# Memory cross-attention moved from plain fp32 matmuls to split float32r (high and low part) operands, with new buffer placement and semaphores

A Trainium2 kernel in raw Bass, reviewed for correctness before it was run.

## The reference

~~~python
import jax, jax.numpy as jnp
from jax import lax
import numpy as np
D_MODEL = 1024
BATCH = 1
SEQ = 512
DEPTH = 1
D_MIX = D_MODEL
CONV_CH = D_MIX // 2
CONV_K = 31
SB_HEADS = 8
SB_HEAD_DIM = (D_MIX - CONV_CH) // SB_HEADS
SB_WIDTH = SB_HEADS * SB_HEAD_DIM
BLOCK_Q = 128
MEM_LEN = 256
MEM_HEADS = 4
MEM_HEAD_DIM = D_MODEL // MEM_HEADS
D_FF = ((8 * D_MODEL // 3 + 127) // 128) * 128
FFN_K = 3
IN_WIDTH = 2 * CONV_CH + 3 * SB_WIDTH
DEEPNORM_ALPHA = (2.0 * DEPTH) ** 0.25
DEEPNORM_BETA = (8.0 * DEPTH) ** -0.25
LN_EPS = 1e-5
kernel_name = "hybrid_conformer_stickbreak_deepnorm_trunk"
def layer_norm(x, g, b):
    xf = x.astype(jnp.float32)
    mu = jnp.mean(xf, axis=-1, keepdims=True)
    var = jnp.mean(jnp.square(xf - mu), axis=-1, keepdims=True)
    y = (xf - mu) * lax.rsqrt(var + LN_EPS)
    return (y * g.astype(jnp.float32) + b.astype(jnp.float32)).astype(x.dtype)
def causal_dwconv(x, w, b):
    k = w.shape[0]
    y = lax.conv_general_dilated(
        x, w[:, None, :].astype(x.dtype), window_strides=(1,), padding=[(k - 1, 0)],
        dimension_numbers=('NWC', 'WIO', 'NWC'), feature_group_count=x.shape[-1])
    return y + b
def stick_breaking_attention(q, k, v):
    bsz, seq, nh, dh = q.shape
    nb = seq // BLOCK_Q
    scale = dh ** -0.5
    qf = q.astype(jnp.float32).transpose(0, 2, 1, 3)
    kf = k.astype(jnp.float32).transpose(0, 2, 1, 3)
    vf = v.astype(jnp.float32).transpose(0, 2, 1, 3)
    q_blocks = qf.reshape(bsz, nh, nb, BLOCK_Q, dh).transpose(2, 0, 1, 3, 4)
    key_pos = jnp.arange(seq)
    def one_block(args):
        q_blk, blk = args
        q_pos = blk * BLOCK_Q + jnp.arange(BLOCK_Q)
        visible = key_pos[None, :] < q_pos[:, None]
        z = jnp.einsum('bhqd,bhkd->bhqk', q_blk, kf) * scale
        log_keep = jnp.where(visible, jax.nn.log_sigmoid(-z), 0.0)
        later = lax.cumsum(log_keep, axis=3, reverse=True) - log_keep
        a = jnp.where(visible, jnp.exp(jax.nn.log_sigmoid(z) + later), 0.0)
        return jnp.einsum('bhqk,bhkd->bhqd', a, vf)
    out = lax.map(one_block, (q_blocks, jnp.arange(nb)))
    out = out.transpose(1, 0, 3, 2, 4).reshape(bsz, seq, nh * dh)
    return out.astype(q.dtype)
def hybrid_mixer(h, w_in, conv_w, conv_b, conv_ln_g, conv_ln_b, w_out):
    bsz, seq, _ = h.shape
    proj = h @ w_in
    glu_a, glu_g, q, k, v = jnp.split(
        proj, [CONV_CH, 2 * CONV_CH, 2 * CONV_CH + SB_WIDTH, 2 * CONV_CH + 2 * SB_WIDTH], axis=-1)
    u = glu_a * jax.nn.sigmoid(glu_g)
    u = causal_dwconv(u, conv_w, conv_b)
    u = jax.nn.silu(layer_norm(u, conv_ln_g, conv_ln_b))
    heads = lambda t: t.reshape(bsz, seq, SB_HEADS, SB_HEAD_DIM)
    a = stick_breaking_attention(heads(q), heads(k), heads(v))
    return jnp.concatenate([u, a], axis=-1) @ w_out
def memory_cross_attention(h, mem, wq, wk, wv, wo):
    bsz, seq, _ = h.shape
    q = (h @ wq).reshape(bsz, seq, MEM_HEADS, MEM_HEAD_DIM).astype(jnp.float32)
    k = (mem @ wk).reshape(bsz, -1, MEM_HEADS, MEM_HEAD_DIM).astype(jnp.float32)
    v = (mem @ wv).reshape(bsz, -1, MEM_HEADS, MEM_HEAD_DIM).astype(jnp.float32)
    s = jnp.einsum('bqhd,bmhd->bhqm', q, k) * (MEM_HEAD_DIM ** -0.5)
    p = jax.nn.softmax(s, axis=-1)
    o = jnp.einsum('bhqm,bmhd->bqhd', p, v).reshape(bsz, seq, D_MODEL).astype(h.dtype)
    return o @ wo
def conv_gated_ffn(h, w_up, conv_w, conv_b, w_down):
    up = causal_dwconv(h @ w_up, conv_w, conv_b)
    val, gate = jnp.split(up, 2, axis=-1)
    return (jax.nn.silu(gate) * val) @ w_down
def setup_inputs(seed: int = 0) -> dict:
    key = jax.random.key(seed)
    ks = jax.random.split(key, 32)
    nrm = lambda k, shape, s: jax.random.normal(k, shape, jnp.float32) * s
    gain = lambda k, n: 1.0 + 0.05 * jax.random.normal(k, (DEPTH, n), jnp.float32)
    bias = lambda k, n: 0.01 * jax.random.normal(k, (DEPTH, n), jnp.float32)
    col = jnp.arange(IN_WIDTH)
    v_scale = jnp.where(col >= 2 * CONV_CH + 2 * SB_WIDTH, DEEPNORM_BETA, 1.0).astype(jnp.float32)
    w_in = nrm(ks[2], (DEPTH, D_MODEL, IN_WIDTH), D_MODEL ** -0.5) * v_scale
    return {
        "x": nrm(ks[0], (BATCH, SEQ, D_MODEL), 1.0),
        "mem": nrm(ks[1], (BATCH, MEM_LEN, D_MODEL), 1.0),
        "w_in": w_in,
        "conv_w": nrm(ks[3], (DEPTH, CONV_K, CONV_CH), CONV_K ** -0.5),
        "conv_b": bias(ks[4], CONV_CH),
        "conv_ln_g": gain(ks[5], CONV_CH),
        "conv_ln_b": bias(ks[6], CONV_CH),
        "w_out": nrm(ks[7], (DEPTH, D_MIX, D_MODEL), D_MIX ** -0.5 * DEEPNORM_BETA),
        "ln1_g": gain(ks[8], D_MODEL),
        "ln1_b": bias(ks[9], D_MODEL),
        "mem_wq": nrm(ks[10], (DEPTH, D_MODEL, D_MODEL), D_MODEL ** -0.5),
        "mem_wk": nrm(ks[11], (DEPTH, D_MODEL, D_MODEL), D_MODEL ** -0.5),
        "mem_wv": nrm(ks[12], (DEPTH, D_MODEL, D_MODEL), D_MODEL ** -0.5 * DEEPNORM_BETA),
        "mem_wo": nrm(ks[13], (DEPTH, D_MODEL, D_MODEL), D_MODEL ** -0.5 * DEEPNORM_BETA),
        "ln2_g": gain(ks[14], D_MODEL),
        "ln2_b": bias(ks[15], D_MODEL),
        "ffn_up": nrm(ks[16], (DEPTH, D_MODEL, 2 * D_FF), D_MODEL ** -0.5),
        "ffn_conv_w": nrm(ks[17], (DEPTH, FFN_K, 2 * D_FF), FFN_K ** -0.5),
        "ffn_conv_b": bias(ks[18], 2 * D_FF),
        "ffn_down": nrm(ks[19], (DEPTH, D_FF, D_MODEL), D_FF ** -0.5 * DEEPNORM_BETA),
        "ln3_g": gain(ks[20], D_MODEL),
        "ln3_b": bias(ks[21], D_MODEL),
    }
def reference(x, mem, w_in, conv_w, conv_b, conv_ln_g, conv_ln_b, w_out, ln1_g, ln1_b,
              mem_wq, mem_wk, mem_wv, mem_wo, ln2_g, ln2_b,
              ffn_up, ffn_conv_w, ffn_conv_b, ffn_down, ln3_g, ln3_b):
    for l in range(DEPTH):
        mix = hybrid_mixer(x, w_in[l], conv_w[l], conv_b[l], conv_ln_g[l], conv_ln_b[l], w_out[l])
        x = layer_norm(DEEPNORM_ALPHA * x + mix, ln1_g[l], ln1_b[l])
        cross = memory_cross_attention(x, mem, mem_wq[l], mem_wk[l], mem_wv[l], mem_wo[l])
        x = layer_norm(DEEPNORM_ALPHA * x + cross, ln2_g[l], ln2_b[l])
        ffn = conv_gated_ffn(x, ffn_up[l], ffn_conv_w[l], ffn_conv_b[l], ffn_down[l])
        x = layer_norm(DEEPNORM_ALPHA * x + ffn, ln3_g[l], ln3_b[l])
    return x
_drawn_inputs = setup_inputs
def setup_inputs(seed=0):
    import zlib
    import numpy as np
    out = dict(_drawn_inputs(seed))
    spreads = {}
    factors = {'conv_b': 8.0,
     'conv_ln_g': 4.317,
     'conv_ln_b': 31.294,
     'ln1_b': 5.465,
     'ln2_b': 5.506,
     'ffn_conv_b': 8.0,
     'ln3_b': 5.509}
    for name, (base, spread) in spreads.items():
        noise = np.random.default_rng([zlib.crc32(name.encode()), seed]).standard_normal(out[name].shape)
        drawn = base * np.exp(spread * noise) if base else spread * noise
        out[name] = __import__('jax').numpy.asarray(drawn.astype(out[name].dtype))
    for name, factor in factors.items():
        out[name] = (out[name] * factor).astype(out[name].dtype)
    return out
~~~

## The kernel before

This version passed the check below.

Parts that the change does not touch are left out, as marked.

~~~python
from contextlib import ExitStack
import concourse.bass as bass
from concourse import mybir
F32 = mybir.dt.float32
F32R = mybir.dt.float32r
U8 = mybir.dt.uint8
ALU = mybir.AluOpType
ACT = mybir.ActivationFunctionType
AX = mybir.AxisListType
P = 128
CLAMP = 40.0
NEG = -1.0e30
def decoder_layer(nc, x, mem, w_in, conv_w, conv_b, conv_ln_g, conv_ln_b, w_out, ln1_g, ln1_b,
                  mem_wq, mem_wk, mem_wv, mem_wo, ln2_g, ln2_b,
                  ffn_up, ffn_conv_w, ffn_conv_b, ffn_down, ln3_g, ln3_b, out):
    _, SEQ, D = x.shape
    MEM = mem.shape[1]
    CONV_K, CH = conv_w.shape[1], conv_w.shape[2]
    FK, FF2 = ffn_conv_w.shape[1], ffn_conv_w.shape[2]
    FF = FF2 // 2
    HEADS, HD = 8, (D - CH) // 8
    MHEADS = 4
    MHD = D // MHEADS
    ALPHA = 2.0 ** 0.25
    EPS = 1e-5
    KT = D // P
    TT = SEQ // P
    MT = MEM // P
    CT = CH // P
    FT = FF // P
    H = D // 2
    QOFF, KOFF, VOFF = 2 * CH, 2 * CH + HEADS * HD, 2 * CH + 2 * HEADS * HD
    PAD = CONV_K - 1
    UP = SEQ + PAD
    RING = 4
    AHEAD = RING - 1
    UW = KT * P
# ... lines 38 to 44 left out
    U_QK = len(units)
    units += [t_unit(w_in, QOFF + i * P) for i in range(2 * HEADS * HD // P)]
    U_V = len(units)
    units += [tok_unit(w_in, r, VOFF) for r in range(KT // 2)]
    U_MK = len(units)
# ... lines 50 to 52 left out
    U_OUT = len(units)
# ... lines 54 to 56 left out
    U_MQ = len(units)
    units += [t_unit(mem_wq, i * P) for i in range(KT)]
    U_MO = len(units)
    units += [tok_unit(mem_wo, r, hf * H) for hf in range(2) for r in range(KT // 2)]
    U_UP = len(units)
    units += [None] * (2 * FT)
    U_DN = len(units)
    units += [tok_unit(ffn_down, r, hf * H) for hf in range(2) for r in range(FT // 2)]
    NU = len(units)
    DN_HALF = FT // 2
    Q_UP = U_UP // RING
    assert U_UP % RING == 0 and FT % 2 == 0
    with ExitStack() as ctx:
        def sem(name):
            return ctx.enter_context(nc.semaphore(name))
        SLAB = 207 * 1024
        SB0 = nc.lookup_mloc(ctx.enter_context(nc.sbuf_tensor("slab", [P, SLAB], U8))).addr
# ... lines 74 to 111 left out
        KB = 1024
# ... lines 113 to 127 left out
        lp_rows = place("lp_rows", [4 * KT, P], at=reg + 31 * KB)
        negtri = place("negtri", [P, P], at=reg + 44 * KB)
        negone = place("negone", [P, P], at=reg + 45 * KB)
        hide = place("hide", [P, P], at=reg + 46 * KB)
        sig = place("sig", [P, SEQ], at=reg + 40 * KB)
        crstd = place("crstd", [P, SEQ], at=reg + 40 * KB)
        SW = 1280
        E = [place(f"E{i}", [P, SW], at=xt_at + 5 * KB * i) for i in range(2)]
        sp_lo = [place(f"sp_lo{i}", [P, SW], F32R, at=xt_at + 5 * KB * i) for i in range(2)]
        sp_hi = [place(f"sp_hi{i}", [P, SW], F32R, at=xt_at + 5 * KB * (2 + i)) for i in range(2)]
        A = [place(f"A{i}", [P, SW], at=xt_at + 5 * KB * (4 + i)) for i in range(2)]
        xaff = [place(f"xaff{i}", [P, 4, P], at=reg + (80 + 2 * i) * KB) for i in range(2)]
        mvtok = place("mvtok", [P, MT, D], at=reg)
        mqT = place("mqT", [P, KT, SEQ], at=reg + 8 * KB)
        pr = [place(f"pr{i}", [P, TT, MEM], at=reg + (56 + 4 * i) * KB) for i in range(2)]
        prT = [place(f"prT{i}", [P, MT, SEQ], at=reg + (64 + 4 * i) * KB) for i in range(2)]
        g_hi = place("g_hi", [P, FT, SEQ], F32R, at=reg)
        g_lo = place("g_lo", [P, FT, SEQ], F32R, at=reg + 4 * FT * SEQ)
        f0 = reg + 8 * FT * SEQ
        yv = [place(f"yv{i}", [P, SEQ], at=f0 + 2 * KB * i) for i in range(2)]
        yg = [place(f"yg{i}", [P, SEQ], at=f0 + 2 * KB * (2 + i)) for i in range(2)]
        bank = [ctx.enter_context(nc.psum_tensor(f"bank{i}", [P, SEQ], F32)) for i in range(8)]
        pA = bank[0:2]
        pT = bank[2:6]
        pX = bank[6:8]
        x_loaded = [sem(f"x_loaded{t}") for t in range(TT)]
        mem_loaded = sem("mem_loaded")
        rows_loaded = sem("rows_loaded")
# ... lines 156 to 166 left out
        z_done, clamp_made, exp_made, ln_made = sem("z_done"), sem("clamp_made"), sem("exp_made"), sem("ln_made")
        sp_made, sphi_made, splo_made = sem("sp_made"), sem("sphi_made"), sem("splo_made")
        s_done, a_made = sem("s_done"), sem("a_made")
        pv_done, pv_hi, pv_lo = sem("pv_done"), sem("pv_hi"), sem("pv_lo")
        cmean_done, ccent_made, csq_made = sem("cmean_done"), sem("ccent_made"), sem("csq_made")
        cvar_done, cln_made, crstd_made = sem("cvar_done"), sem("cln_made"), sem("crstd_made")
        cnorm_made, cact_made, chi_made, clo_made = sem("cnorm_made"), sem("cact_made"), sem("chi_made"), sem("clo_made")
        cve_made = sem("cve_made")
        tok_done, tok_read = sem("tok_done"), sem("tok_read")
        st_made, ag_made, ve_made, lv_made, rs_made = sem("st_made"), sem("ag_made"), sem("ve_made"), sem("lv_made"), sem("rs_made")
        gain_made, ln_made2 = sem("gain_made"), sem("ln_done")
        norm_made, aff_made, aff1_made = sem("norm_made"), sem("aff_made"), sem("aff1_made")
        mv_read = sem("mv_read")
        cs_done, cmax_made, cexp_made = sem("cs_done"), sem("cmax_made"), sem("cexp_made")
        crec_made, cp_made = sem("crec_made"), sem("cprob_made")
        ct_done, ct_read0, ct_read1 = sem("ct_done"), sem("ct_read0"), sem("ct_read1")
        co_done, co_hi, co_lo = sem("co_done"), sem("co_hi"), sem("co_lo")
        yv_made, yg_made = sem("yv_made"), sem("yg_made")
        tv1, tg1, tv2, tg2 = sem("tapv1"), sem("tapg1"), sem("tapv2"), sem("tapg2")
        silu_made, gm_made, ghi_made, glo_made = sem("silu_made"), sem("gm_made"), sem("ghi_made"), sem("glo_made")
        stored = sem("stored")
        LATE = 2
        J_QK, J_MK, J_MQ = 0, 2 * TT, 2 * TT + KT
        TILE_BANK = [0, 1] * TT + [0, 1] * ((KT - LATE) // 2) + [1] * LATE + [0, 1] * (KT // 2)
        H_MEAN, H_SQUARE, H_VAR, H_RSTD, H_SILU, H_PARTS = 2, 3, 4, 5, 6, 7
        def tiles_before(j, b):
            return TILE_BANK[:j].count(b)
        G_MEM, G_LN1, G_LN2 = 2 * TT, 2 * TT + 2 * MT, 4 * TT + 2 * MT
# ... lines 195 to 200 left out
        SEG = {0: (0, 0, 0), 1: (1, 0, 512), 3: (1, 384, 896), 2: (2, 0, 1024)}
        BANKW = [(0, 512), (512, 512), (1024, 256)]
        def zbank(h, b):
            return (pT[0], pT[1], pX[0])[b] if h % 2 == 0 else (pT[2], pT[3], pX[1])[b]
        HALF_END = [U_OUT + RING, U_OUT + 2 * RING, U_MO + RING, U_MO + 2 * RING, U_DN + DN_HALF, U_DN + 2 * DN_HALF]
# ... lines 206 to 274 left out
        def _(act):
            def convert_in(q, s):
                act.wait_ge(raw_loaded[s], 16 * (q + 1))
                if not isinstance(q, int) or q:
                    act.wait_ge(unit_used, RING * (q - 1) + s + 1)
                nc.scalar.copy(w_hi[s][:, :], w_raw[s][:, :]).then_inc(hi_made, 1)
            def convert(u):
                if u < NU:
                    convert_in(u // RING, u % RING)
            def turn_hi(g, dst, t):
                act.wait_ge(tr_done, g + 1)
                nc.scalar.copy(dst[:, 4 * (g % 2):4 * (g % 2) + 4, t * P:(t + 1) * P],
                               turn_bank(g)[:, :].rearrange("p (k n) -> p k n", k=4)).then_inc(tr_hi, 1)
            def tile(u, j, dst, scale=1.0):
                act.wait_ge(unit_used, u + 1)
                n = dst.shape[1]
                b = TILE_BANK[j]
                nc.scalar.activation(dst, pA[b][:, 0:n], ACT.Copy, scale=scale).then_inc(tile_read[b], 1)
            nc.scalar.preload_act_table_set("sigmoid_and_others")
            for t in range(TT):
# ... lines 295 to 300 left out
            for c in range(CT):
                convert(2 * c + AHEAD)
                act.wait_ge(unit_used, 2 * c + 1)
                if c:
                    act.wait_ge(u_made, c)
                nc.scalar.activation(sig[:, :], pA[0][:, :], ACT.Sigmoid).then_inc(sig_made, 1)
                if c == 0:
                    act.wait_ge(rows_turned, 1)
                    nc.scalar.copy(cw[:, :, :], pT[0][:, 0:CT * CONV_K].rearrange("p (c k) -> p c k", c=CT)).then_inc(params_ready, 1)
                    nc.scalar.copy(cp[:, :], pT[1][:, 0:3 * CT]).then_inc(params_ready, 1)
                    nc.scalar.copy(lp[:, :, :], pT[1][:, P:P + 4 * KT].rearrange("p (i k) -> p i k", i=4)).then_inc(params_ready, 1)
                    nc.scalar.copy(fp[:, :, :], pT[2][:, 0:(FK + 1) * 2 * FT].rearrange("p (k c) -> p k c", k=FK + 1)).then_inc(params_ready, 1)
                convert(2 * c + 1 + AHEAD)
            for t in range(MT):
# ... lines 315 to 317 left out
            for dst, src in ((ident_r, ident), (negtri_r, negtri), (negone_r, negone), (hide_r, hide)):
                nc.scalar.copy(dst[:, :], src[:, :]).then_inc(consts_round, 1)
            for i in range(8):
                convert(U_QK + i + AHEAD)
# ... lines 322 to 324 left out
            for t in range(TT):
# ... lines 326 to 330 left out
                else:
                    act.wait_ge(unit_used, U_V + RING)
                nc.scalar.copy(vtok[:, t, :], pT[t][:, :]).then_inc(v_read, 1)
            def softplus_parts(h):
                for b, (c0, w) in enumerate(BANKW):
# ... lines 336 to 346 left out
            def head_out_hi(h):
                act.wait_ge(pv_done, h + 1)
                p0 = HD * (h % 2)
                nc.scalar.copy(mix_hi[p0:p0 + HD, CT + h // 2, :], pA[0][p0:p0 + HD, :]).then_inc(pv_hi, 1)
            nc.scalar.preload_act_table_set("natural_log_exp_and_others")
            for i in range(KT - LATE):
# ... lines 353 to 380 left out
                        act.wait_ge(cnorm_made, c + 1)
                        nc.scalar.activation(cacc[:, c, :], cacc[:, c, :], ACT.Silu, scale=cp[:, CT + c:CT + c + 1],
                                             bias=cp[:, 2 * CT + c:2 * CT + c + 1]).then_inc(cact_made, 1)
                    nc.scalar.preload_act_table_set("natural_log_exp_and_others")
            convert(U_MV0 + RING)
            convert(U_MV0 + RING + 1)
            head_out_hi(HEADS - 1)
            convert(U_MV0 + RING + 2)
            convert(U_MV0 + RING + 3)
            def mem_values(hf, banks):
                act.wait_ge(unit_used, (U_MV0, U_MV1)[hf] + RING)
                for m in range(MT):
                    nc.scalar.copy(mvtok[:, m, hf * H:(hf + 1) * H], banks[m][:, :]).then_inc(mv_read, 1)
            mem_values(0, (pA[1], pX[0]))
            def ln_rstd(n):
                t = n % TT
                act.wait_ge(ve_made, n + 1)
                nc.scalar.activation(lnvar[:, t:t + 1], vareps[:, t:t + 1], ACT.Ln).then_inc(lv_made, 1)
                act.wait_ge(lv_made, n + 1)
                nc.scalar.activation(rstd[:, t:t + 1], lnvar[:, t:t + 1], ACT.Exp, scale=-0.5).then_inc(rs_made, 1)
            def turn2(g0, t):
                layer = 0 if g0 == G_LN1 else 1
                n = layer * TT + t
                g = g0 + 2 * t
                act.wait_ge(tr_done, g + 1)
                if n:
                    act.wait_ge(tr_lo, G_LN1 + 2 * n - 1)
                for k in range(4):
                    ins = nc.scalar.activation(xaff[0][:, k, :], turn_bank(g)[:, k * P:(k + 1) * P], ACT.Identity,
                                               scale=lp[:, 2 * layer, k:k + 1], bias=lp[:, 2 * layer + 1, k:k + 1])
                ins.then_inc(aff_made, 1)
                act.wait_ge(aff_made, n + 1)
                nc.scalar.copy(xt_hi[:, 0:4, t * P:(t + 1) * P], xaff[0][:, :, :]).then_inc(tr_hi, 1)
                act.wait_ge(aff1_made, n + 1)
                nc.scalar.copy(xt_hi[:, 4:8, t * P:(t + 1) * P], xaff[1][:, :, :]).then_inc(tr_hi, 1)
            for u in range(4):
                convert(U_OUT + RING + u)
# ... lines 418 to 429 left out
            turn2(G_LN1, 3)
            convert(U_MQ + 1)
            convert(U_MQ + 2)
            mem_values(1, pT)
            def cross_exp(h):
                act.wait_ge(cmax_made, h + 1)
                if h >= 2:
                    act.wait_ge(ct_done, MT * (h - 1))
                for t in range(TT):
                    nc.scalar.activation(pr[h % 2][:, t, :], pT[2 * (h % 2) + t // 2][:, MEM * (t % 2):MEM * (t % 2) + MEM],
                                         ACT.Exp, bias=cmx[:, h, t:t + 1],
                                         accum_out=csum[:, h, t:t + 1]).then_inc(cexp_made, 1)
            def cross_turn0(h):
                act.wait_ge(ct_done, MT * h + 1)
                if h >= 2:
                    act.wait_ge(co_done, 2 * (h - 1))
                nc.scalar.copy(prT[h % 2][:, 0, :], pX[0][:, :]).then_inc(ct_read0, 1)
            def cross_out_hi(h):
                for d in range(2):
                    act.wait_ge(co_done, 2 * h + d + 1)
                    nc.scalar.copy(mix_hi[:, 2 * h + d, :], pA[d][:, :]).then_inc(co_hi, 1)
            for i in range(KT):
                convert(U_MQ + i + AHEAD)
                tile(U_MQ + i, J_MQ + i, mqT[:, i, :], MHD ** -0.5)
                if i == 5:
                    cross_exp(0)
                if i == 7:
                    cross_exp(1)
            cross_turn0(0)
            for h in range(MHEADS):
                if h + 2 < MHEADS:
                    cross_exp(h + 2)
                if h + 1 < MHEADS:
                    cross_turn0(h + 1)
                cross_out_hi(h)
            convert(U_MO + AHEAD)
            for u in range(4):
                convert(U_MO + RING + u)
            ln_rstd(TT + 0)
            ln_rstd(TT + 1)
            turn2(G_LN2, 0)
            ln_rstd(TT + 2)
            turn2(G_LN2, 1)
            convert(U_UP)
            convert(U_UP + 1)
            ln_rstd(TT + 3)
# ... lines 476 to 478 left out
            def ffn_silu(i, b):
                act.wait_ge(tg2, i + 1)
                nc.scalar.activation(yg[b][:, :], yg[b][:, :], ACT.Silu).then_inc(silu_made, 1)
            def ffn_pair(j, b, first=False, last=False):
                i = 2 * j + b
                q, s = Q_UP + j, 2 * b
                convert_in(q + (s + AHEAD) // RING, (s + AHEAD) % RING)
                if not first:
                    act.wait_ge(glo_made, i - 1)
                act.wait_ge(unit_used, RING * q + s + 1)
                nc.scalar.activation(yv[b][:, :], bank[2 * b][:, :], ACT.Identity,
                                     scale=fp[:, FK - 1, bass.ds(i, 1)], bias=fp[:, FK, bass.ds(i, 1)]).then_inc(yv_made, 1)
                convert_in(q + (s + 1 + AHEAD) // RING, (s + 1 + AHEAD) % RING)
                act.wait_ge(unit_used, RING * q + s + 2)
                nc.scalar.activation(yg[b][:, :], bank[2 * b + 1][:, :], ACT.Identity,
                                     scale=fp[:, FK - 1, bass.ds(FT + i, 1)],
# ... lines 495 to 513 left out
        def _(dve):
            def convert_in(q, s):
                dve.wait_ge(hi_made, RING * q + s + 1)
                nc.vector.tensor_tensor(w_lo[s][:, :], w_raw[s][:, :], w_hi[s][:, :].bitcast(F32),
                                        ALU.subtract).then_inc(lo_made, 1)
            def convert(u):
                if u < NU:
                    convert_in(u // RING, u % RING)
            def turn_lo(g, hi, lo, t):
                dve.wait_ge(tr_hi, g + 1)
                k0 = 4 * (g % 2)
                nc.vector.tensor_tensor(lo[:, k0:k0 + 4, t * P:(t + 1) * P],
                                        turn_bank(g)[:, :].rearrange("p (k n) -> p k n", k=4),
                                        hi[:, k0:k0 + 4, t * P:(t + 1) * P].bitcast(F32), ALU.subtract).then_inc(tr_lo, 1)
            taps = [(c, j) for c in range(CT) for j in range(CONV_K + 1)]
            at = [0]
# ... lines 530 to 554 left out
            for c in range(CT):
# ... lines 556 to 558 left out
                convert(2 * c + 1 + AHEAD)
                dve.wait_ge(unit_used, 2 * c + 2)
                dve.wait_ge(sig_made, c + 1)
                nc.vector.tensor_tensor(upad[:, c, PAD:UP], pA[1][:, :], sig[:, :], ALU.mult).then_inc(u_made, 1)
                if c == 0:
                    dve.wait_ge(params_ready, 4)
# ... lines 565 to 580 left out
            def softplus(h):
# ... lines 582 to 588 left out
                for b, (c0, w) in enumerate(BANKW):
                    dve.wait_ge(sphi_made, 3 * h + b + 1)
                    nc.vector.tensor_tensor(sp_lo[h % 2][:, c0:c0 + w], E[h % 2][:, c0:c0 + w],
                                            sp_hi[h % 2][:, c0:c0 + w].bitcast(F32), ALU.subtract).then_inc(splo_made, 1)
            def head_out_lo(h):
                dve.wait_ge(pv_hi, h + 1)
                p0 = HD * (h % 2)
                nc.vector.tensor_tensor(mix_lo[p0:p0 + HD, CT + h // 2, :], pA[0][p0:p0 + HD, :],
                                        mix_hi[p0:p0 + HD, CT + h // 2, :].bitcast(F32), ALU.subtract).then_inc(pv_lo, 1)
            for i in range(KT - LATE):
                convert(U_MK + i + AHEAD)
# ... lines 600 to 608 left out
            for h in range(HEADS):
# ... lines 610 to 617 left out
                if h == H_MEAN:
                    dve.wait_ge(cmean_done, 1)
                    for c in range(CT):
                        nc.vector.tensor_tensor(cacc[:, c, :], cacc[:, c, :], pA[1][:, :], ALU.subtract).then_inc(ccent_made, 1)
                if h == H_VAR:
                    dve.wait_ge(cvar_done, 1)
                    nc.vector.tensor_scalar(crstd[:, :], pA[1][:, :], EPS, None, ALU.add).then_inc(cve_made, 1)
                if h == H_RSTD:
                    dve.wait_ge(crstd_made, 1)
                    for c in range(CT):
                        nc.vector.tensor_tensor(cacc[:, c, :], cacc[:, c, :], crstd[:, :], ALU.mult).then_inc(cnorm_made, 1)
                if h == H_PARTS:
                    for c in range(CT):
                        dve.wait_ge(cact_made, c + 1)
                        nc.vector.tensor_copy(mix_hi[:, c, :], cacc[:, c, :]).then_inc(chi_made, 1)
                    for c in range(CT):
                        dve.wait_ge(chi_made, c + 1)
                        nc.vector.tensor_tensor(mix_lo[:, c, :], cacc[:, c, :], mix_hi[:, c, :].bitcast(F32),
                                                ALU.subtract).then_inc(clo_made, 1)
                if h + 2 < HEADS:
                    softplus(h + 2)
                if h < H_MEAN:
                    conv_taps(3)
            convert(U_MV0 + RING)
            convert(U_MV0 + RING + 1)
            head_out_lo(HEADS - 1)
            convert(U_MV0 + RING + 2)
            convert(U_MV0 + RING + 3)
            def residual(n, hf):
                t = n % TT
                half = 2 * (n // TT) + hf
                idx = half * TT + t
                if t < TT - 1:
                    dve.wait_ge(tok_done, (TT - 1) * half + t + 1)
                else:
                    dve.wait_ge(unit_used, HALF_END[half])
                if half and hf == 0:
                    dve.wait_ge(ln_made2, TT * (n // TT - 1) + t + 1)
                xs = xres[:, t, hf * H:(hf + 1) * H]
                nc.vector.scalar_tensor_tensor(xs, xs, ALPHA, tok_bank(n // TT, t)[:, :], ALU.mult, ALU.add).then_inc(tok_read, 1)
                dve.wait_ge(tok_read, idx + 1)
                nc.vector.bn_stats(stats[:, t, 6 * hf:6 * hf + 6], xs).then_inc(st_made, 1)
                return idx
            def moments(n):
# ... lines 662 to 667 left out
            def normalize(n):
# ... lines 669 to 671 left out
                nc.vector.tensor_scalar(xres[:, t, :], xres[:, t, :], mv[:, t, 0:1], rstd[:, t:t + 1],
                                        ALU.subtract, ALU.mult).then_inc(norm_made, 1)
            def gains(layer, t, i):
                n = layer * TT + t
                if i == 0:
                    dve.wait_ge(tr_done, (G_LN1, G_LN2)[layer] + 2 * t + 2)
                    dve.wait_ge(ln_loaded, 32 * (layer + 1))
                    nc.vector.tensor_tensor(xres[:, t, :], xres[:, t, :], ln_gb[:, 0, :], ALU.mult).then_inc(gain_made, 1)
                else:
                    dve.wait_ge(gain_made, n + 1)
                    nc.vector.tensor_tensor(xres[:, t, :], xres[:, t, :], ln_gb[:, 1, :], ALU.add).then_inc(ln_made2, 1)
            def last_norm(n):
# ... lines 684 to 687 left out
                nc.vector.scalar_tensor_tensor(xres[:, t, :], xres[:, t, :], mv[:, t, 0:1], ln_gb[:, 0, :],
                                               ALU.subtract, ALU.mult).then_inc(gain_made, 1)
                dve.wait_ge(gain_made, n + 1)
                dve.wait_ge(rs_made, n + 1)
                nc.vector.scalar_tensor_tensor(xres[:, t, :], xres[:, t, :], rstd[:, t:t + 1], ln_gb[:, 1, :],
                                               ALU.mult, ALU.add).then_inc(ln_made2, 1)
            def turn2(g0, t):
                layer = 0 if g0 == G_LN1 else 1
                g = g0 + 2 * t
                dve.wait_ge(tr_done, g + 2)
                if g > G_LN1:
                    dve.wait_ge(tr_lo, g)
                for k in range(4):
                    ins = nc.vector.tensor_scalar(xaff[1][:, k, :], turn_bank(g + 1)[:, k * P:(k + 1) * P],
# ... lines 702 to 704 left out
                for hf in range(2):
                    dve.wait_ge(tr_hi, g + hf + 1)
                    k0 = 4 * hf
                    nc.vector.tensor_tensor(xt_lo[:, k0:k0 + 4, t * P:(t + 1) * P], xaff[hf][:, :, :],
                                            xt_hi[:, k0:k0 + 4, t * P:(t + 1) * P].bitcast(F32),
                                            ALU.subtract).then_inc(tr_lo, 1)
            for t in range(TT - 1):
                residual(t, 0)
# ... lines 713 to 719 left out
            normalize(2)
            turn2(G_LN1, 1)
            convert(U_MV1)
            convert(U_MV1 + 1)
            normalize(3)
            convert(U_MV1 + 2)
            turn2(G_LN1, 2)
            convert(U_MV1 + 3)
            convert(U_MQ)
            turn2(G_LN1, 3)
            convert(U_MQ + 1)
            convert(U_MQ + 2)
            def cross_max(h):
                for i in range(2):
                    dve.wait_ge(cs_done, 2 * h + i + 1)
                    ins = nc.vector.tensor_reduce(cmx[:, h, 2 * i:2 * i + 2],
                                                  pT[2 * (h % 2) + i][:, :].rearrange("p (t m) -> p t m", t=2),
                                                  AX.X, ALU.max, negate=True)
                ins.then_inc(cmax_made, 1)
            def cross_norm(h):
                dve.wait_ge(cexp_made, TT * (h + 1))
                nc.vector.reciprocal(crec[:, h, :], csum[:, h, :]).then_inc(crec_made, 1)
                dve.wait_ge(crec_made, h + 1)
                for t in range(TT):
                    nc.vector.tensor_scalar(pr[h % 2][:, t, :], pr[h % 2][:, t, :], crec[:, h, t:t + 1], None,
                                            ALU.mult).then_inc(cp_made, 1)
            def cross_turn1(h):
                dve.wait_ge(ct_done, MT * h + 2)
                if h >= 2:
                    dve.wait_ge(co_done, 2 * (h - 1))
                nc.vector.tensor_copy(prT[h % 2][:, 1, :], pX[1][:, :]).then_inc(ct_read1, 1)
            def cross_out_lo(h):
                for d in range(2):
                    dve.wait_ge(co_hi, 2 * h + d + 1)
                    nc.vector.tensor_tensor(mix_lo[:, 2 * h + d, :], pA[d][:, :], mix_hi[:, 2 * h + d, :].bitcast(F32),
                                            ALU.subtract).then_inc(co_lo, 1)
            for i in range(KT):
                convert(U_MQ + i + AHEAD)
                gains(0, i // 2, i % 2)
                if i == 4:
                    cross_max(0)
                if i == 6:
                    cross_norm(0)
                    cross_max(1)
            cross_norm(1)
            cross_turn1(0)
            for h in range(MHEADS):
                if h + 2 < MHEADS:
                    cross_max(h + 2)
                if h + 1 < MHEADS:
                    cross_turn1(h + 1)
                if h + 2 < MHEADS:
                    cross_norm(h + 2)
                cross_out_lo(h)
            convert(U_MO + AHEAD)
            for t in range(TT - 1):
                residual(TT + t, 0)
            for u in range(3):
                convert(U_MO + RING + u)
            residual(2 * TT - 1, 0)
            convert(U_MO + RING + 3)
            normalize(TT + 0)
            normalize(TT + 1)
# ... lines 783 to 791 left out
            def ffn_tap(y, ps, tap, col, ready, n, signal):
                back = FK - 1 - tap
                dve.wait_ge(ready, n + 1)
                nc.vector.scalar_tensor_tensor(y[:, back:SEQ], ps[:, 0:SEQ - back], fp[:, tap, bass.ds(col, 1)],
                                               y[:, back:SEQ], ALU.mult, ALU.add).then_inc(signal, 1)
            def ffn_gate(i, b):
                hi_i, lo_i = (g[:, :, :].rearrange("p k n -> p (k n)")[:, bass.ds(SEQ * i, SEQ)] for g in (g_hi, g_lo))
                dve.wait_ge(silu_made, i + 1)
                nc.vector.tensor_tensor(yv[b][:, :], yv[b][:, :], yg[b][:, :], ALU.mult).then_inc(gm_made, 1)
                dve.wait_ge(gm_made, i + 1)
                nc.vector.tensor_copy(hi_i, yv[b][:, :]).then_inc(ghi_made, 1)
                dve.wait_ge(ghi_made, i + 1)
                nc.vector.tensor_tensor(lo_i, yv[b][:, :], hi_i.bitcast(F32), ALU.subtract).then_inc(glo_made, 1)
            def ffn_pair(j, b, first=False, last=False):
                i = 2 * j + b
                q, s = Q_UP + j, 2 * b
# ... lines 808 to 840 left out
        def _(pe):
            def turn(g, src):
                if 6 <= g < G_MEM:
                    pe.wait_ge(tr_lo, g - 5)
                if g >= G_LN1 and (g - G_LN1) % (2 * TT) in (4, 5):
                    pe.wait_ge(tr_lo, g - 3)
                for k in range(4):
                    c0 = (4 * (g % 2) + k) * P
                    ins = nc.tensor.transpose(turn_bank(g)[:, k * P:(k + 1) * P], src[:, c0:c0 + P], ident[:, :])
                ins.then_inc(tr_done, 1)
            def turn2(g0, t, n):
                pe.wait_ge(norm_made, n + 1)
                turn(g0 + 2 * t, xres[:, t, :])
                turn(g0 + 2 * t + 1, xres[:, t, :])
            def t_tile(u, dst, hi, lo, t0=0, t1=SEQ):
                return t_tile_in(u // RING, u % RING, dst, hi, lo, t0, t1)
            def t_tile_in(q, s, dst, hi, lo, t0=0, t1=SEQ):
# ... lines 858 to 866 left out
                return ins
            def t_proj(u, j, hi, lo):
                b = TILE_BANK[j]
                if tiles_before(j, b):
                    pe.wait_ge(tile_read[b], tiles_before(j, b))
                t_tile(u, pA[b], hi, lo).then_inc(unit_used, 1)
            def tok_part(u, dst, hi, lo, t, k0, first, last):
                s = u % RING
# ... lines 875 to 882 left out
            def tok_tile(u0, n, t, dst, hi, lo, k0, first, last, done, parts=None):
                for r in range(n):
# ... lines 885 to 887 left out
                    if t == TT - 1:
                        ins.then_inc(unit_used, 1)
                if t < TT - 1 and last:
                    ins.then_inc(done, 1)
# ... lines 892 to 970 left out
            def conv_average(src, done):
                for c in range(CT):
                    ins = nc.tensor.matmul(pA[1][:, :], avg[:, :], src[:, c, :], start=(c == 0), stop=(c == CT - 1))
                ins.then_inc(done, 1)
            pe.wait_ge(tr_lo, G_LN1)
            for t in range(TT):
                tok_tile(U_V, RING, t, pT[t][:, :], xt_hi, xt_lo, 0, True, True, v_done)
            pe.wait_ge(consts_round, 4)
            for i in range(KT - LATE):
                t_proj(U_MK + i, J_MK + i, mt_hi, mt_lo)
                if i == 0:
                    pe.wait_ge(v_read, TT)
                    for b in range(2):
                        pe.wait_ge(tile_read[b], tiles_before(J_MK, b))
                    scores(0)
                if i == 3:
                    scores(1)
            def mem_value(u0, r, banks, tiles=range(MT)):
                for m in tiles:
                    ins = tok_part(u0 + r, banks[m][:, :], mt_hi, mt_lo, m, 2 * r, r == 0, r == RING - 1)
                if MT - 1 in tiles:
                    ins.then_inc(unit_used, 1)
            banks = (pA[1], pX[0])
            for h in range(HEADS):
# ... lines 995 to 998 left out
                if h == 1:
                    pe.wait_ge(tile_read[0], tiles_before(J_MQ, 0))
                if h:
                    head_out(h - 1)
                if h == H_MEAN:
                    pe.wait_ge(tap_done, CT * (CONV_K + 1))
                    pe.wait_ge(tile_read[1], tiles_before(J_MQ, 1))
                    conv_average(cacc, cmean_done)
                if h == H_VAR:
# ... lines 1008 to 1023 left out
            def half_and_turns(u0, half, g0, n0):
# ... lines 1025 to 1032 left out
                tok_tile(u0 + 2, 2, t, pT[t][:, :], mix_hi, mix_lo, 4, False, True, tok_done)
            pe.wait_ge(mv_read, MT)
            half_and_turns(U_OUT + RING, 1, G_LN1, 0)
            pe.wait_ge(tr_lo, G_LN1 + 4)
            for r in range(RING):
                mem_value(U_MV1, r, pT)
                if r == 1:
                    turn2(G_LN1, 3, 3)
            def cross_scores(h):
                if h >= 2:
                    pe.wait_ge(cexp_made, TT * (h - 1))
                for t in range(TT):
                    for d in range(2):
                        k = 2 * h + d
                        ins = nc.tensor.matmul(pT[2 * (h % 2) + t // 2][:, MEM * (t % 2):MEM * (t % 2) + MEM],
                                               mqT[:, k, t * P:(t + 1) * P], mkT[:, k, :],
                                               start=(d == 0), stop=(d == 1))
                    if t % 2:
                        ins.then_inc(cs_done, 1)
            def cross_turn(h):
                pe.wait_ge(cp_made, TT * (h + 1))
                if h:
                    pe.wait_ge(ct_read0, h)
                    pe.wait_ge(ct_read1, h)
                for m in range(MT):
                    for t in range(TT):
                        ins = nc.tensor.transpose(pX[m][:, t * P:(t + 1) * P], pr[h % 2][:, t, m * P:(m + 1) * P],
                                                  ident[:, :])
                    ins.then_inc(ct_done, 1)
            def cross_out(h):
                pe.wait_ge(ct_read0, h + 1)
                pe.wait_ge(ct_read1, h + 1)
                for d in range(2):
                    if h:
                        pe.wait_ge(co_lo, 2 * (h - 1) + d + 1)
                    c0 = h * MHD + d * P
                    for m in range(MT):
                        ins = nc.tensor.matmul(pA[d][:, :], mvtok[:, m, c0:c0 + P], prT[h % 2][:, m, :],
                                               start=(m == 0), stop=(m == MT - 1))
                    ins.then_inc(co_done, 1)
            pe.wait_ge(tr_lo, G_LN2)
            for i in range(KT):
                t_proj(U_MQ + i, J_MQ + i, xt_hi, xt_lo)
                if i == 3:
                    pe.wait_ge(mv_read, 2 * MT)
                if i in (3, 5):
                    for b in range(2):
                        pe.wait_ge(tile_read[b], tiles_before(J_MQ + i - 1, b))
                    cross_scores(i // 2 - 1)
            for b in range(2):
                pe.wait_ge(tile_read[b], tiles_before(J_MQ + KT, b))
            cross_turn(0)
            for h in range(MHEADS):
                if h + 2 < MHEADS:
                    cross_scores(h + 2)
                if h + 1 < MHEADS:
                    cross_turn(h + 1)
                cross_out(h)
            for t in range(TT):
                tok_half(U_MO, 2, t, mix_hi, mix_lo, [(co_lo, 2 * (r + 1)) for r in range(RING)] if t == 0 else None)
            half_and_turns(U_MO + RING, 3, G_LN2, TT)
            pe.wait_ge(tr_lo, G_LN2 + TT)
            for u in range(AHEAD):
                t_tile(U_UP + u, bank[u], xt_hi, xt_lo, 0, cut)
                if u == 1:
                    turn2(G_LN2, 3, TT + 3)
            pe.wait_ge(tr_lo, G_LN2 + 2 * TT)
            for u in range(AHEAD):
                t_tile(U_UP + u, bank[u], xt_hi, xt_lo, cut, SEQ).then_inc(unit_used, 1)
            t_tile(U_UP + AHEAD, bank[AHEAD], xt_hi, xt_lo).then_inc(unit_used, 1)
            with pe.Fori(1, FT // 2) as j:
                for s in range(RING):
                    i = 2 * j + s // 2
                    pe.wait_ge((tv2, tg2)[s % 2], i - 1)
                    t_tile_in(Q_UP + j, s, bank[s], xt_hi, xt_lo).then_inc(unit_used, 1)
            for hf in range(2):
                for r0 in range(0, DN_HALF, RING):
# ... lines 1110 to 1117 left out
_INS = ['x', 'mem', 'w_in', 'conv_w', 'conv_b', 'conv_ln_g', 'conv_ln_b', 'w_out', 'ln1_g', 'ln1_b',
        'mem_wq', 'mem_wk', 'mem_wv', 'mem_wo', 'ln2_g', 'ln2_b',
        'ffn_up', 'ffn_conv_w', 'ffn_conv_b', 'ffn_down', 'ln3_g', 'ln3_b']
def kernel(**inputs):
# ... lines 1122 to 1127 left out
    for name in _INS:
        a = _np.ascontiguousarray(inputs[name])
        arrays[f"in_{name}_dram"] = a
        args.append(nc.dram_tensor(f"in_{name}_dram", a.shape, _mybir.dt.from_np(a.dtype), kind="ExternalInput").ap())
    shape = inputs["x"].shape
    args.append(nc.dram_tensor("out_dram", shape, _mybir.dt.float32, kind="ExternalOutput").ap())
# ... lines 1134 to 1137 left out
~~~

## The change

The score and value matmuls of the memory cross-attention ran on plain fp32 operands. This version splits queries, keys, values and transposed probabilities into a float32r high part and a float32r remainder. Each product becomes three accumulating matmuls (high·high, high·low, low·high), the scheme the projections already use. ScalarE writes the high parts and VectorE the low parts. The new tensors are laid over dead regions of the slab, and semaphores that count the low parts replace the old read counters.

~~~diff
--- before.py
+++ after.py
@@ -136,12 +136,17 @@
         sp_lo = [place(f"sp_lo{i}", [P, SW], F32R, at=xt_at + 5 * KB * i) for i in range(2)]
         sp_hi = [place(f"sp_hi{i}", [P, SW], F32R, at=xt_at + 5 * KB * (2 + i)) for i in range(2)]
         A = [place(f"A{i}", [P, SW], at=xt_at + 5 * KB * (4 + i)) for i in range(2)]
         xaff = [place(f"xaff{i}", [P, 4, P], at=reg + (80 + 2 * i) * KB) for i in range(2)]
-        mvtok = place("mvtok", [P, MT, D], at=reg)
-        mqT = place("mqT", [P, KT, SEQ], at=reg + 8 * KB)
+        mv_hi = place("mv_hi", [P, MT, D], F32R, at=reg)
+        mv_lo = place("mv_lo", [P, MT, D], F32R, at=reg + 88 * KB)
+        mk_hi = place("mk_hi", [P, KT, MEM], F32R, at=reg + 80 * KB)
+        mk_lo = place("mk_lo", [P, KT, MEM], F32R, at=reg + 72 * KB)
+        mq_hi = place("mq_hi", [P, KT, SEQ], F32R, at=reg + 8 * KB)
+        mq_lo = place("mq_lo", [P, KT, SEQ], F32R, at=reg + 40 * KB)
         pr = [place(f"pr{i}", [P, TT, MEM], at=reg + (56 + 4 * i) * KB) for i in range(2)]
-        prT = [place(f"prT{i}", [P, MT, SEQ], at=reg + (64 + 4 * i) * KB) for i in range(2)]
+        prT_hi = [place(f"prT_hi{i}", [P, MT, SEQ], F32R, at=xt_at + 4 * i * KB) for i in range(2)]
+        prT_lo = [place(f"prT_lo{i}", [P, MT, SEQ], F32R, at=xt_at + (8 + 4 * i) * KB) for i in range(2)]
         g_hi = place("g_hi", [P, FT, SEQ], F32R, at=reg)
         g_lo = place("g_lo", [P, FT, SEQ], F32R, at=reg + 4 * FT * SEQ)
         f0 = reg + 8 * FT * SEQ
         yv = [place(f"yv{i}", [P, SEQ], at=f0 + 2 * KB * i) for i in range(2)]
@@ -175,12 +180,13 @@
         tok_done, tok_read = sem("tok_done"), sem("tok_read")
         st_made, ag_made, ve_made, lv_made, rs_made = sem("st_made"), sem("ag_made"), sem("ve_made"), sem("lv_made"), sem("rs_made")
         gain_made, ln_made2 = sem("gain_made"), sem("ln_done")
         norm_made, aff_made, aff1_made = sem("norm_made"), sem("aff_made"), sem("aff1_made")
-        mv_read = sem("mv_read")
+        mvhi_made, mv_read = sem("mvhi_made"), sem("mv_read")
+        mkhi_made, mklo_made, mqlo_made = sem("mkhi_made"), sem("mklo_made"), sem("mqlo_made")
         cs_done, cmax_made, cexp_made = sem("cs_done"), sem("cmax_made"), sem("cexp_made")
         crec_made, cp_made = sem("crec_made"), sem("cprob_made")
-        ct_done, ct_read0, ct_read1 = sem("ct_done"), sem("ct_read0"), sem("ct_read1")
+        ct_done, cthi_made, ctlo_made = sem("ct_done"), sem("cthi_made"), sem("ctlo_made")
         co_done, co_hi, co_lo = sem("co_done"), sem("co_hi"), sem("co_lo")
         yv_made, yg_made = sem("yv_made"), sem("yg_made")
         tv1, tg1, tv2, tg2 = sem("tapv1"), sem("tapg1"), sem("tapv2"), sem("tapg2")
         silu_made, gm_made, ghi_made, glo_made = sem("silu_made"), sem("gm_made"), sem("ghi_made"), sem("glo_made")
@@ -389,9 +395,9 @@
             convert(U_MV0 + RING + 3)
             def mem_values(hf, banks):
                 act.wait_ge(unit_used, (U_MV0, U_MV1)[hf] + RING)
                 for m in range(MT):
-                    nc.scalar.copy(mvtok[:, m, hf * H:(hf + 1) * H], banks[m][:, :]).then_inc(mv_read, 1)
+                    nc.scalar.copy(mv_hi[:, m, hf * H:(hf + 1) * H], banks[m][:, :]).then_inc(mvhi_made, 1)
             mem_values(0, (pA[1], pX[0]))
             def ln_rstd(n):
                 t = n % TT
                 act.wait_ge(ve_made, n + 1)
@@ -438,30 +444,37 @@
                 for t in range(TT):
                     nc.scalar.activation(pr[h % 2][:, t, :], pT[2 * (h % 2) + t // 2][:, MEM * (t % 2):MEM * (t % 2) + MEM],
                                          ACT.Exp, bias=cmx[:, h, t:t + 1],
                                          accum_out=csum[:, h, t:t + 1]).then_inc(cexp_made, 1)
-            def cross_turn0(h):
-                act.wait_ge(ct_done, MT * h + 1)
+            def cross_turn_hi(h):
                 if h >= 2:
                     act.wait_ge(co_done, 2 * (h - 1))
-                nc.scalar.copy(prT[h % 2][:, 0, :], pX[0][:, :]).then_inc(ct_read0, 1)
+                for m in range(MT):
+                    act.wait_ge(ct_done, MT * h + m + 1)
+                    nc.scalar.copy(prT_hi[h % 2][:, m, :], pX[m][:, :]).then_inc(cthi_made, 1)
             def cross_out_hi(h):
                 for d in range(2):
                     act.wait_ge(co_done, 2 * h + d + 1)
                     nc.scalar.copy(mix_hi[:, 2 * h + d, :], pA[d][:, :]).then_inc(co_hi, 1)
             for i in range(KT):
                 convert(U_MQ + i + AHEAD)
-                tile(U_MQ + i, J_MQ + i, mqT[:, i, :], MHD ** -0.5)
+                tile(U_MQ + i, J_MQ + i, mq_hi[:, i, :], MHD ** -0.5)
+                if i == 0:
+                    for b in range(2):
+                        act.wait_ge(tile_read[b], tiles_before(J_MQ, b))
+                    act.wait_ge(tr_lo, G_LN2)
+                    for m in range(2):
+                        nc.scalar.copy(mk_hi[:, 4 * m:4 * m + 4, :], mkT[:, 4 * m:4 * m + 4, :]).then_inc(mkhi_made, 1)
                 if i == 5:
                     cross_exp(0)
                 if i == 7:
                     cross_exp(1)
-            cross_turn0(0)
+            cross_turn_hi(0)
             for h in range(MHEADS):
                 if h + 2 < MHEADS:
                     cross_exp(h + 2)
                 if h + 1 < MHEADS:
-                    cross_turn0(h + 1)
+                    cross_turn_hi(h + 1)
                 cross_out_hi(h)
             convert(U_MO + AHEAD)
             for u in range(4):
                 convert(U_MO + RING + u)
@@ -642,8 +655,15 @@
             convert(U_MV0 + RING + 1)
             head_out_lo(HEADS - 1)
             convert(U_MV0 + RING + 2)
             convert(U_MV0 + RING + 3)
+            def mem_values_lo(hf, banks):
+                for m in range(MT):
+                    dve.wait_ge(mvhi_made, MT * hf + m + 1)
+                    cols = slice(hf * H, (hf + 1) * H)
+                    nc.vector.tensor_tensor(mv_lo[:, m, cols], banks[m][:, :], mv_hi[:, m, cols].bitcast(F32),
+                                            ALU.subtract).then_inc(mv_read, 1)
+            mem_values_lo(0, (pA[1], pX[0]))
             def residual(n, hf):
                 t = n % TT
                 half = 2 * (n // TT) + hf
                 idx = half * TT + t
@@ -728,8 +748,9 @@
             convert(U_MQ)
             turn2(G_LN1, 3)
             convert(U_MQ + 1)
             convert(U_MQ + 2)
+            mem_values_lo(1, pT)
             def cross_max(h):
                 for i in range(2):
                     dve.wait_ge(cs_done, 2 * h + i + 1)
                     ins = nc.vector.tensor_reduce(cmx[:, h, 2 * i:2 * i + 2],
@@ -742,33 +763,44 @@
                 dve.wait_ge(crec_made, h + 1)
                 for t in range(TT):
                     nc.vector.tensor_scalar(pr[h % 2][:, t, :], pr[h % 2][:, t, :], crec[:, h, t:t + 1], None,
                                             ALU.mult).then_inc(cp_made, 1)
-            def cross_turn1(h):
-                dve.wait_ge(ct_done, MT * h + 2)
-                if h >= 2:
-                    dve.wait_ge(co_done, 2 * (h - 1))
-                nc.vector.tensor_copy(prT[h % 2][:, 1, :], pX[1][:, :]).then_inc(ct_read1, 1)
+            def cross_turn_lo(h):
+                for m in range(MT):
+                    dve.wait_ge(cthi_made, MT * h + m + 1)
+                    nc.vector.tensor_tensor(prT_lo[h % 2][:, m, :], pX[m][:, :], prT_hi[h % 2][:, m, :].bitcast(F32),
+                                            ALU.subtract).then_inc(ctlo_made, 1)
+            def query_lo(i):
+                b = TILE_BANK[J_MQ + i]
+                dve.wait_ge(tile_read[b], tiles_before(J_MQ + i, b) + 1)
+                nc.vector.scalar_tensor_tensor(mq_lo[:, i, :], pA[b][:, :], MHD ** -0.5, mq_hi[:, i, :].bitcast(F32),
+                                               ALU.mult, ALU.subtract).then_inc(mqlo_made, 1)
             def cross_out_lo(h):
                 for d in range(2):
                     dve.wait_ge(co_hi, 2 * h + d + 1)
                     nc.vector.tensor_tensor(mix_lo[:, 2 * h + d, :], pA[d][:, :], mix_hi[:, 2 * h + d, :].bitcast(F32),
                                             ALU.subtract).then_inc(co_lo, 1)
             for i in range(KT):
                 convert(U_MQ + i + AHEAD)
+                query_lo(i)
+                if i == 0:
+                    for m in range(2):
+                        dve.wait_ge(mkhi_made, m + 1)
+                        nc.vector.tensor_tensor(mk_lo[:, 4 * m:4 * m + 4, :], mkT[:, 4 * m:4 * m + 4, :],
+                                                mk_hi[:, 4 * m:4 * m + 4, :].bitcast(F32), ALU.subtract).then_inc(mklo_made, 1)
                 gains(0, i // 2, i % 2)
                 if i == 4:
                     cross_max(0)
                 if i == 6:
                     cross_norm(0)
                     cross_max(1)
             cross_norm(1)
-            cross_turn1(0)
+            cross_turn_lo(0)
             for h in range(MHEADS):
                 if h + 2 < MHEADS:
                     cross_max(h + 2)
                 if h + 1 < MHEADS:
-                    cross_turn1(h + 1)
+                    cross_turn_lo(h + 1)
                 if h + 2 < MHEADS:
                     cross_norm(h + 2)
                 cross_out_lo(h)
             convert(U_MO + AHEAD)
@@ -1043,45 +1075,48 @@
                     pe.wait_ge(cexp_made, TT * (h - 1))
                 for t in range(TT):
                     for d in range(2):
                         k = 2 * h + d
-                        ins = nc.tensor.matmul(pT[2 * (h % 2) + t // 2][:, MEM * (t % 2):MEM * (t % 2) + MEM],
-                                               mqT[:, k, t * P:(t + 1) * P], mkT[:, k, :],
-                                               start=(d == 0), stop=(d == 1))
+                        o = pT[2 * (h % 2) + t // 2][:, MEM * (t % 2):MEM * (t % 2) + MEM]
+                        qh, ql = mq_hi[:, k, t * P:(t + 1) * P], mq_lo[:, k, t * P:(t + 1) * P]
+                        nc.tensor.matmul(o, qh, mk_hi[:, k, :], start=(d == 0), stop=False)
+                        nc.tensor.matmul(o, qh, mk_lo[:, k, :], start=False, stop=False)
+                        ins = nc.tensor.matmul(o, ql, mk_hi[:, k, :], start=False, stop=(d == 1))
                     if t % 2:
                         ins.then_inc(cs_done, 1)
             def cross_turn(h):
                 pe.wait_ge(cp_made, TT * (h + 1))
                 if h:
-                    pe.wait_ge(ct_read0, h)
-                    pe.wait_ge(ct_read1, h)
+                    pe.wait_ge(ctlo_made, MT * h)
                 for m in range(MT):
                     for t in range(TT):
                         ins = nc.tensor.transpose(pX[m][:, t * P:(t + 1) * P], pr[h % 2][:, t, m * P:(m + 1) * P],
                                                   ident[:, :])
                     ins.then_inc(ct_done, 1)
             def cross_out(h):
-                pe.wait_ge(ct_read0, h + 1)
-                pe.wait_ge(ct_read1, h + 1)
+                pe.wait_ge(ctlo_made, MT * (h + 1))
                 for d in range(2):
                     if h:
                         pe.wait_ge(co_lo, 2 * (h - 1) + d + 1)
                     c0 = h * MHD + d * P
                     for m in range(MT):
-                        ins = nc.tensor.matmul(pA[d][:, :], mvtok[:, m, c0:c0 + P], prT[h % 2][:, m, :],
-                                               start=(m == 0), stop=(m == MT - 1))
+                        vh, vl = mv_hi[:, m, c0:c0 + P], mv_lo[:, m, c0:c0 + P]
+                        nc.tensor.matmul(pA[d][:, :], vh, prT_hi[h % 2][:, m, :], start=(m == 0), stop=False)
+                        nc.tensor.matmul(pA[d][:, :], vh, prT_lo[h % 2][:, m, :], start=False, stop=False)
+                        ins = nc.tensor.matmul(pA[d][:, :], vl, prT_hi[h % 2][:, m, :], start=False, stop=(m == MT - 1))
                     ins.then_inc(co_done, 1)
             pe.wait_ge(tr_lo, G_LN2)
             for i in range(KT):
-                t_proj(U_MQ + i, J_MQ + i, xt_hi, xt_lo)
+                if i >= 2:
+                    pe.wait_ge(mqlo_made, i - 1)
+                t_tile(U_MQ + i, pA[i % 2], xt_hi, xt_lo).then_inc(unit_used, 1)
                 if i == 3:
                     pe.wait_ge(mv_read, 2 * MT)
+                    pe.wait_ge(mklo_made, 2)
                 if i in (3, 5):
-                    for b in range(2):
-                        pe.wait_ge(tile_read[b], tiles_before(J_MQ + i - 1, b))
+                    pe.wait_ge(mqlo_made, i - 1)
                     cross_scores(i // 2 - 1)
-            for b in range(2):
-                pe.wait_ge(tile_read[b], tiles_before(J_MQ + KT, b))
+            pe.wait_ge(mqlo_made, KT)
             cross_turn(0)
             for h in range(MHEADS):
                 if h + 2 < MHEADS:
                     cross_scores(h + 2)
~~~

## The check

The check is the build for the chip, then a run in the instruction-level simulator with its race detector on. The run must end, and the outputs must be finite and agree with the reference within bounds. The ways it can end:

A. it passes
B. a data race: two accesses to the same memory (SBUF, PSUM or DRAM) that nothing orders, a PSUM bank conflict among them
C. a semaphore race: a wait that different increments can meet, or an increment or clear that is not ordered with a wait and can change what the wait sees
D. deadlock or hang: instructions wait on each other for ever, whether the build finds the cycle, the simulator stops, or the run times out
E. NaN or inf turns up in an output or on the way
F. wrong values: finite, but they differ from the reference by more than the check allows
G. a read of memory that was never written or still holds another tile's data, or an access out of bounds
H. the build refuses the kernel: no space, an operand or instruction that the hardware rules do not allow, or a check of the builder such as low-precision accumulation
I. the chip stops the program with an error

## The review, before the run

**SBUF placement (least trusted, because some placements are not shown).** `mv_hi` 0–8 KB and `mq_hi` 8–24 KB replace `mvtok` and `mqT` exactly.
- `prT_hi` and `prT_lo` fill `xt_at`+0..16 KB, which is `xt_hi` (8·512·4 bytes). Its last readers are the `U_MQ` matmuls. The first `prT_hi` write waits `ct_done`, which PE raises after those matmuls. LN2's `xt_hi` writes wait `tr_done`, which follows every `cross_out`.
- `mk_hi` at 80–88 KB covers `xaff`. ACT waits `tr_lo, G_LN2` first, so LN1's `xaff` reads are over. LN2's `xaff` writes wait `tr_done`, after the last `cross_scores`.
- `mq_lo` at 40–56 KB appears to lie on `mix_lo`, since `crstd` and the constants there die before the mixer parts are written. If so, slot k matches slot k. `cross_out_lo(h)` writes slots 2h and 2h+1 only after `co_done` of head h, and PE ran `cross_scores(h)` earlier. The w_out reads precede `U_MQ` on PE.
- `mk_lo` at 72 KB fits an in-place subtraction over `mkT`, as `sp_lo` over `E` already does. `mkhi_made` orders ACT's read of each half before the overwrite.
- `mv_lo` at 88–96 KB is first written while the memory operand `mt_hi/mt_lo` and `mkT` are live. `pr`, the old `prT` and `xaff` rule out most other places for `mkT`. The remaining sizes suggest that 88 KB held conv data, already dead. This is inferred.

**Values.** `mvhi_made` and `mv_read` each rise by MT=2 per half. DVE waits `MT * hf + m + 1`, up to 4. PE's `mv_read, MT` guards pA[1] and pX[0] before the turns. `mv_read, 2 * MT` at i=3 guards pT[0..1] before `cross_scores(0)`. ACT has finished a bank before DVE reads it, so there is no PSUM collision.

**Queries.** `TILE_BANK` from J_MQ=16 is [0,1]·4, so `pA[i % 2]` agrees with it. `tiles_before(16, b)` is 7 and 9, and `query_lo(0)` waits for 8. Dropping `t_proj`'s wait for i=0,1 is safe: PE waited for those `tile_read` counts in the head loop, and `tr_lo, G_LN2` closes the turn-bank reads. From i=2, `mqlo_made, i - 1` means tile i−2 was read by both engines. Scores at i=3 need queries 0,1 (`mqlo_made` 2), and at i=5 queries 2,3 (4). `mklo_made, 2` covers both key halves.

**Transposed probabilities.** `cthi_made` and `ctlo_made` rise by 2 per head. `cross_turn(h)` waits `MT * h` before overwriting pX, and `cross_out(h)` waits `MT * (h + 1)`. ACT reuses `prT_hi[h % 2]` after `co_done` 2(h−1), which is the end of `cross_out(h-2)`. DVE inherits that order through `cthi_made`. `cross_out(0)` follows `mqlo_made, KT`, so both pA banks are free.

**Deadlock.** DVE converts U_MQ+i+3 before `query_lo(i)`. ACT's matching convert needs only unit i−1. PE tile i needs `query_lo(i-2)`. `cross_max(0)` on DVE trip 4 needs scores issued after tile 3, and `cross_exp(0)` on ACT trip 5 needs that maximum. In the head loop, `cross_turn_lo(h+1)` waits for ACT behind `cross_exp(h+2)`. That waits for `cross_max(h+2)`, which is earlier on DVE. No cycle was found.

**Semaphores.** Each new one has a single incrementing engine, and `mv_read` moves wholly to DVE. Four more in total is no concern.

**PSUM flags.** The Trainium skill's PSUM page says a starting matmul clears written-bits for the whole bank. The even-t group is complete before the odd-t group starts in the same bank, so only bits are cleared and its data stays. Each group has one start and one stop.

**Dtypes and numerics.** Every float32r operand comes from an instruction that writes float32r. Moving widths of 256 and 512 are within a bank. The scale 256^-0.5 = 1/16 is exact, so `(pA * 1/16) - mq_hi` is the true remainder. The dropped low·low term is tiny. All slots are written before being read.

A 0.86, B 0.05, C 0.01, D 0.02, E 0.01, F 0.03, G 0.01, H 0.01, I 0.00

Forecast: A

## The result

The version passed the check.

## Why

The change does two things that are easy to get wrong. It adds a second reader to PSUM banks that one engine used to drain alone (VectorE for `pX[1]`, ScalarE for the others), and it lays new tensors over old ones. The passing run reported no race in either. The reasons below are read from the code.

**Query banks.** Each `U_MQ` tile in `pA` is now read twice, first by ScalarE into `mq_hi` and then by VectorE into `mq_lo`.
- `dve.wait_ge(tile_read[b], tiles_before(J_MQ + i, b) + 1)` puts the second read after the first. With `J_MQ` = 16, the counts before the queries are 7 for bank 0 and 9 for bank 1, so `query_lo(0)` waits for 8.
- PE refills a bank under `pe.wait_ge(mqlo_made, i - 1)`, which means tile i−2 has been read by both engines.
- Had PE kept the old `tile_read` wait, it could have overwritten the bank while VectorE was still subtracting. Had VectorE waited on `unit_used` instead, both engines could have read one bank at once. The Trainium skill's page "PSUM — Partial Sum Buffer" counts read against read as a collision.

**Scores.** `cross_scores(0)` reads query slices 0 and 1 after `mqlo_made` reaches 2, and `cross_scores(1)` reads slices 2 and 3 after it reaches 4. `pe.wait_ge(mklo_made, 2)` covers both key halves. PE has already waited for the same count before tile i, so the score waits on `mqlo_made` repeat it. With both waits lower by one, PE could read an `mq_lo` slice before it is written.

**Transposed probabilities.** `cthi_made` and `ctlo_made` rise by two per head.
- `pe.wait_ge(ctlo_made, MT * h)` frees `pX` before the next head's transposes, and `MT * (h + 1)` makes the operands ready. VectorE waits for ScalarE first, so the low-part count implies the high part.
- The `prT_hi` buffers alternate. ScalarE rewrites one only after `act.wait_ge(co_done, 2 * (h - 1))`, when `cross_out(h-2)` has finished. VectorE inherits that order through `cthi_made`.

**Key parts over `xaff`.** `mk_hi` starts at `reg + 80 * KB`, where `xaff` lies. `act.wait_ge(tr_lo, G_LN2)` holds the copy until the first norm's subtractions have read `xaff`. The same order already follows from `tile(U_MQ, ...)`, which waits for a `unit_used` count that PE raises after its own `pe.wait_ge(tr_lo, G_LN2)`, so this wait states the order directly rather than adding it. Without either, the copy could overwrite data that VectorE was still to read. The second norm's writes wait for `tr_done`, which PE raises after the last scores.

**Accumulation.** Each output region has one `start`, on the first of its six matmuls. The two regions that share a score bank run one after the other, so the second start clears bits only after the first sum is complete. A `start` on every triple would have discarded the first contraction half.

**Numerics.** The scale is 256^-0.5 = 1/16, a power of two, so `(pA * 1/16) - mq_hi` uses the same scaled value that ScalarE rounded. Of the four products, the low·low one is dropped.

**Not settled.** The placements of `mkT`, `xt_hi` and `mix_lo` stand in lines left out above, so their exact overlap with `mk_lo`, the `prT` parts and `mq_lo` is inferred. What held the bytes of `mv_lo` before is also inferred. The run shows that no conflict was reported, not why each placement is free. No run with one of these waits removed is shown. No error figures or timings are shown either, so any gain is not run.

## On a chip

No chip run is shown. The skill's PSUM page says that a bank collision on the chip raises an error and can corrupt data, so the new order between ScalarE and VectorE on `pA`, `pX` and the value banks matters there too; by the code, semaphores attached to the reading instructions give that order. How closely the chip's float32r rounding matches the simulator's, and so how exact the high and low parts are, rests on nothing shown.

## The review in hindsight

The forecast of a pass was right. The deciding step was to take each wait that the change removed or replaced and find what now gives the same guarantee. For `t_proj` it noted that "Dropping `t_proj`'s wait for i=0,1 is safe" because PE had already waited for those counts, and that `mqlo_made, i - 1` covers the later tiles. It also placed the overlays in time, for instance `mq_lo` against the later `cross_out_lo` writes, slot by slot.

One small flaw is that it states "`prT_hi` and `prT_lo` fill `xt_at`+0..16 KB, which is `xt_hi`" as a fact, while the line that places `xt_hi` is among those left out. The neighbouring claims about `mix_lo` and `mv_lo` are properly marked as inferred. The order it gives, after the `U_MQ` matmuls and before the second norm's writes, would also protect `xt_lo` at that address, so the conclusion does not depend on it.

## What to carry to other kernels

When a PSUM bank gains a second reader, let the second reader wait for the first, and move the writer's wait to the count of the last reader. Two engines reading one bank and quadrant at once is a collision, as noted above. When one matmul becomes several accumulating ones and each output region has its own start, keep that start single, and finish one region before another issues its start in the same bank and quadrant. When a tensor is laid over an old one, find the last reader of the old data and the next writer of that place, and name the wait that orders each.
